# RWKV phase: a new interleaving schedule for the per-pair preparation loop, and a different engine for zeroing the block-diagonal tiles

A Trainium2 kernel in Tile, reviewed for correctness before it was run.

## The reference

~~~python
import math
import jax
import jax.numpy as jnp
from jax import lax
import numpy as np
D_MODEL = 1024
BATCH = 1
SEQ = 512
DEPTH = 2
N_MIXERS = 4
EPS = 1e-6
MACARON_W = 0.5
D_FF = 2816
ROPE_BASE = 10000.0
REL_BUCKETS = 32
REL_MAX_DIST = 128
MLA_HEADS = 16
MLA_Q_RANK = 384
MLA_KV_RANK = 256
MLA_NOPE = 64
MLA_ROPE = 32
MLA_V = 64
MLA_Q_BLOCK = 128
RWKV_HEAD = 64
RWKV_HEADS = D_MODEL // RWKV_HEAD
RWKV_DECAY_LORA = 64
RWKV_A_LORA = 64
RWKV_GATE_LORA = 160
RWKV_GN_EPS = 64e-5
MOBA_HEADS = 16
MOBA_HEAD_DIM = D_MODEL // MOBA_HEADS
MOBA_BLOCK = 256
MOBA_TOPK = 3
MOBA_Q_CHUNK = 32
RET_HEADS = 4
RET_DK = D_MODEL // RET_HEADS
RET_DV = 2 * D_MODEL // RET_HEADS
RET_CHUNK = 128
RET_GN_EPS = 1e-5
kernel_name = 'hybrid_mla_rwkv7_moba_retnet_macaron_adaln'
def _rmsnorm(x, g):
    xf = x.astype(jnp.float32)
    y = xf * lax.rsqrt(jnp.mean(xf * xf, axis=-1, keepdims=True) + EPS)
    return (y * g.astype(jnp.float32)).astype(x.dtype)
def _modulate(x, g, shift, scale):
    return _rmsnorm(x, g) * (1 + scale[:, None, :]) + shift[:, None, :]
def _groupnorm_heads(y, w, b, eps):
    B, S, H, N = y.shape
    yf = y.astype(jnp.float32)
    mu = jnp.mean(yf, axis=-1, keepdims=True)
    var = jnp.mean(jnp.square(yf - mu), axis=-1, keepdims=True)
    yn = ((yf - mu) * lax.rsqrt(var + eps)).reshape(B, S, H * N)
    return yn * w.astype(jnp.float32) + b.astype(jnp.float32)
def _swiglu(h, w_in, w_out):
    gt, up = jnp.split(h @ w_in, 2, axis=-1)
    return (jax.nn.silu(gt) * up) @ w_out
def _rope_tables(seq, dim):
    inv = ROPE_BASE ** (-jnp.arange(0, dim, 2, dtype=jnp.float32) / dim)
    ang = jnp.arange(seq, dtype=jnp.float32)[:, None] * inv[None, :]
    return jnp.cos(ang), jnp.sin(ang)
def _apply_rope(x, cos, sin):
    half = x.shape[-1] // 2
    x1 = x[..., :half].astype(jnp.float32)
    x2 = x[..., half:].astype(jnp.float32)
    c = cos[None, :, None, :]
    s = sin[None, :, None, :]
    return jnp.concatenate([x1 * c - x2 * s, x1 * s + x2 * c], axis=-1).astype(x.dtype)
def _t5_bucket(dist):
    n = jnp.maximum(dist, 0)
    max_exact = REL_BUCKETS // 2
    nf = jnp.maximum(n, max_exact).astype(jnp.float32)
    large = max_exact + (jnp.log(nf / max_exact) / math.log(REL_MAX_DIST / max_exact)
                         * (REL_BUCKETS - max_exact)).astype(jnp.int32)
    large = jnp.minimum(large, REL_BUCKETS - 1)
    return jnp.where(n < max_exact, n, large)
def _dense_causal_attention(q, k, v):
    B, S, H, dq = q.shape
    dv = v.shape[-1]
    nq = S // MLA_Q_BLOCK
    qb = q.reshape(B, nq, MLA_Q_BLOCK, H, dq).transpose(1, 0, 3, 2, 4)
    kpos = jnp.arange(S)
    def one_block(args):
        qi, bi = args
        s = jnp.einsum('bhqd,bkhd->bhqk', qi, k).astype(jnp.float32)
        qpos = bi * MLA_Q_BLOCK + jnp.arange(MLA_Q_BLOCK)
        s = jnp.where(kpos[None, :] <= qpos[:, None], s, -jnp.inf)
        p = jax.nn.softmax(s, axis=-1).astype(v.dtype)
        return jnp.einsum('bhqk,bkhd->bqhd', p, v)
    o = lax.map(one_block, (qb, jnp.arange(nq)))
    return o.transpose(1, 0, 2, 3, 4).reshape(B, S, H * dv)
def _mla_mixer(h, w_in, q_norm, w_uq, kv_norm, w_ukv, w_out):
    B, S, _ = h.shape
    H = MLA_HEADS
    cq, ckv, k_rope = jnp.split(h @ w_in, [MLA_Q_RANK, MLA_Q_RANK + MLA_KV_RANK], axis=-1)
    q = (_rmsnorm(cq, q_norm) @ w_uq).reshape(B, S, H, MLA_NOPE + MLA_ROPE)
    kv = (_rmsnorm(ckv, kv_norm) @ w_ukv).reshape(B, S, H, MLA_NOPE + MLA_V)
    cos, sin = _rope_tables(S, MLA_ROPE)
    q = jnp.concatenate([q[..., :MLA_NOPE], _apply_rope(q[..., MLA_NOPE:], cos, sin)], axis=-1)
    k_rope = jnp.broadcast_to(_apply_rope(k_rope[:, :, None, :], cos, sin), (B, S, H, MLA_ROPE))
    k = jnp.concatenate([kv[..., :MLA_NOPE], k_rope], axis=-1)
    v = kv[..., MLA_NOPE:]
    o = _dense_causal_attention(q * (MLA_NOPE + MLA_ROPE) ** -0.5, k, v)
    return o @ w_out
def _rwkv7_mixer(h, mu, w_rkv, w0, wd1, wd2, a0, wa1, wa2, wg1, wg2, k_k, k_a, r_k, gn_w, gn_b, w_out):
    B, S, D = h.shape
    H, N = RWKV_HEADS, RWKV_HEAD
    xx = jnp.pad(h, ((0, 0), (1, 0), (0, 0)))[:, :-1] - h
    xs = h[:, :, None, :] + xx[:, :, None, :] * mu
    rkv = jnp.einsum('bsnd,nde->bsne', xs[:, :, :3], w_rkv)
    r, k, v = rkv[:, :, 0], rkv[:, :, 1], rkv[:, :, 2]
    xw, xa, xg = xs[:, :, 3], xs[:, :, 4], xs[:, :, 5]
    w = -jax.nn.softplus(-(w0 + jnp.tanh(xw @ wd1) @ wd2)) - 0.5
    decay = jnp.exp(-jnp.exp(w.astype(jnp.float32)))
    a = jax.nn.sigmoid((a0 + (xa @ wa1) @ wa2).astype(jnp.float32))
    g = jax.nn.sigmoid(xg @ wg1) @ wg2
    kk = (k * k_k).astype(jnp.float32).reshape(B, S, H, N)
    kk = kk / jnp.maximum(jnp.sqrt(jnp.sum(kk * kk, axis=-1, keepdims=True)), 1e-12)
    k_mod = k.astype(jnp.float32) * (1 + (a - 1) * k_a.astype(jnp.float32))
    def heads(t):
        return t.astype(jnp.float32).reshape(B, S, H, N)
    r_h, k_h, v_h, a_h, w_h = heads(r), heads(k_mod), heads(v), heads(a), heads(decay)
    def tm(t):
        return t.transpose(1, 0, 2, 3)
    def step(state, inp):
        r_t, w_t, k_t, v_t, ka_t, kb_t = inp
        sa = jnp.einsum('bhvk,bhk->bhv', state, ka_t)
        state = (state * w_t[:, :, None, :] + sa[..., None] * kb_t[:, :, None, :]
                 + v_t[..., None] * k_t[:, :, None, :])
        return state, jnp.einsum('bhvk,bhk->bhv', state, r_t)
    state0 = jnp.zeros((B, H, N, N), jnp.float32)
    _, y = lax.scan(step, state0, (tm(r_h), tm(w_h), tm(k_h), tm(v_h), tm(-kk), tm(kk * a_h)))
    y = y.transpose(1, 0, 2, 3)
    yn = _groupnorm_heads(y, gn_w, gn_b, RWKV_GN_EPS)
    bonus = (jnp.sum(r_h * k_h * r_k.astype(jnp.float32), axis=-1, keepdims=True) * v_h).reshape(B, S, D)
    return ((yn + bonus) * g.astype(jnp.float32)).astype(h.dtype) @ w_out
def _moba_mixer(h, w_in, rel_table, w_out):
    B, S, _ = h.shape
    H, dh, BLK, QC = MOBA_HEADS, MOBA_HEAD_DIM, MOBA_BLOCK, MOBA_Q_CHUNK
    qkv = (h @ w_in).reshape(B, S, 3, H, dh)
    q = qkv[:, :, 0].transpose(0, 2, 1, 3) * dh ** -0.5
    k = qkv[:, :, 1].transpose(0, 2, 1, 3)
    v = qkv[:, :, 2].transpose(0, 2, 1, 3)
    nb = -(-S // BLK)
    K = min(MOBA_TOPK, nb)
    pad = nb * BLK - S
    kb = jnp.pad(k, ((0, 0), (0, 0), (0, pad), (0, 0))).reshape(B, H, nb, BLK, dh)
    vb = jnp.pad(v, ((0, 0), (0, 0), (0, pad), (0, 0))).reshape(B, H, nb, BLK, dh)
    kmean = jnp.mean(kb.astype(jnp.float32), axis=3)
    table_t = rel_table.astype(jnp.float32).T
    nc = S // QC
    qc = q.reshape(B, H, nc, QC, dh).transpose(2, 0, 1, 3, 4)
    b_ix = jnp.arange(B)[:, None, None, None]
    h_ix = jnp.arange(H)[None, :, None, None]
    blk_ids = jnp.arange(nb)
    offs = jnp.arange(BLK)
    def chunk(args):
        qi, ci = args
        start = ci * QC
        qpos = start + jnp.arange(QC)
        own = start // BLK
        gate = jnp.einsum('bhqd,bhnd->bhqn', qi.astype(jnp.float32), kmean)
        gate = jnp.where(blk_ids < own, gate, -jnp.inf)
        top_s, top_i = lax.top_k(gate, K)
        valid = jnp.isfinite(top_s)
        k_sel = kb[b_ix, h_ix, top_i]
        v_sel = vb[b_ix, h_ix, top_i]
        pos_sel = top_i[..., None] * BLK + offs
        bias_sel = table_t[h_ix[..., None], _t5_bucket(qpos[:, None, None] - pos_sel)]
        s_sel = jnp.einsum('bhqd,bhqjkd->bhqjk', qi, k_sel).astype(jnp.float32) + bias_sel
        s_sel = jnp.where(valid[..., None], s_sel, -jnp.inf).reshape(B, H, QC, K * BLK)
        k_own = lax.dynamic_index_in_dim(kb, own, axis=2, keepdims=False)
        v_own = lax.dynamic_index_in_dim(vb, own, axis=2, keepdims=False)
        dist_own = qpos[:, None] - (own * BLK + offs)[None, :]
        s_own = jnp.einsum('bhqd,bhkd->bhqk', qi, k_own).astype(jnp.float32) + table_t[:, _t5_bucket(dist_own)]
        s_own = jnp.where(dist_own >= 0, s_own, -jnp.inf)
        p = jax.nn.softmax(jnp.concatenate([s_sel, s_own], axis=-1), axis=-1).astype(v.dtype)
        p_sel = p[..., :K * BLK].reshape(B, H, QC, K, BLK)
        p_own = p[..., K * BLK:]
        return (jnp.einsum('bhqjk,bhqjkd->bhqd', p_sel, v_sel)
                + jnp.einsum('bhqk,bhkd->bhqd', p_own, v_own))
    o = lax.map(chunk, (qc, jnp.arange(nc)))
    o = o.transpose(1, 0, 3, 2, 4).reshape(B, S, H * dh)
    return o @ w_out
def _retnet_mixer(h, w_in, gn_w, gn_b, w_out):
    B, S, D = h.shape
    H, DK, DV, C = RET_HEADS, RET_DK, RET_DV, RET_CHUNK
    q, k, v, g = jnp.split(h @ w_in, [D, 2 * D, 4 * D], axis=-1)
    cos, sin = _rope_tables(S, DK)
    q = _apply_rope(q.reshape(B, S, H, DK), cos, sin).astype(jnp.float32)
    k = _apply_rope(k.reshape(B, S, H, DK) * DK ** -0.5, cos, sin).astype(jnp.float32)
    v = v.reshape(B, S, H, DV).astype(jnp.float32)
    log_gamma = jnp.log1p(-jnp.exp2(-5.0 - jnp.arange(H, dtype=jnp.float32)))
    idx = jnp.arange(C, dtype=jnp.float32)
    diff = idx[:, None] - idx[None, :]
    dmask = jnp.where(diff >= 0, jnp.exp(jnp.maximum(diff, 0.0)[None] * log_gamma[:, None, None]), 0.0)
    zeta = jnp.exp((C - 1 - idx)[None, :] * log_gamma[:, None])
    xi = jnp.exp((idx + 1)[None, :] * log_gamma[:, None])
    gamma_c = jnp.exp(C * log_gamma)
    nc = S // C
    def chunks(t):
        return t.reshape(B, nc, C, H, t.shape[-1]).transpose(1, 0, 3, 2, 4)
    def step(R, inp):
        qc, kc, vc = inp
        inner = jnp.einsum('bhnd,bhmd->bhnm', qc, kc) * dmask
        o = (jnp.einsum('bhnm,bhme->bhne', inner, vc)
             + jnp.einsum('bhnd,bhde->bhne', qc, R) * xi[None, :, :, None])
        R = gamma_c[None, :, None, None] * R + jnp.einsum('bhmd,hm,bhme->bhde', kc, zeta, vc)
        return R, o
    R0 = jnp.zeros((B, H, DK, DV), jnp.float32)
    _, o = lax.scan(step, R0, (chunks(q), chunks(k), chunks(v)))
    o = o.transpose(1, 0, 3, 2, 4).reshape(B, S, H, DV)
    yn = _groupnorm_heads(o, gn_w, gn_b, RET_GN_EPS)
    return (jax.nn.silu(g.astype(jnp.float32)) * yn).astype(h.dtype) @ w_out
def setup_inputs(seed: int = 0) -> dict:
    key = jax.random.key(seed)
    ks = iter(jax.random.split(key, 48))
    f32 = jnp.float32
    def nrm(shape, scale):
        return scale * jax.random.normal(next(ks), shape, f32)
    def uni(shape, lo, hi):
        return jax.random.uniform(next(ks), shape, f32, lo, hi)
    D = D_MODEL
    n_mla, n_rwkv, n_moba, n_ret = [len(range(m, DEPTH, N_MIXERS)) for m in range(N_MIXERS)]
    gate_offset = jnp.zeros((3,), f32).at[2].set(1.0)
    return {
        'x': nrm((BATCH, SEQ, D), 1.0),
        'c': nrm((BATCH, D), 1.0),
        'ada_w': nrm((DEPTH, D, 9 * D), 0.2 * D ** -0.5),
        'ada_b': (nrm((DEPTH, 3, 3, D), 0.02) + gate_offset[None, None, :, None]).reshape(DEPTH, 9 * D),
        'norm_g': 1.0 + nrm((DEPTH, 3, D), 0.05),
        'ffn_w_in': nrm((DEPTH, 2, D, 2 * D_FF), D ** -0.5),
        'ffn_w_out': nrm((DEPTH, 2, D_FF, D), D_FF ** -0.5),
        'final_g': 1.0 + nrm((D,), 0.05),
        'rel_table': nrm((REL_BUCKETS, MOBA_HEADS), 0.5),
        'mla_w_in': nrm((n_mla, D, MLA_Q_RANK + MLA_KV_RANK + MLA_ROPE), D ** -0.5),
        'mla_q_norm': 1.0 + nrm((n_mla, MLA_Q_RANK), 0.05),
        'mla_w_uq': nrm((n_mla, MLA_Q_RANK, MLA_HEADS * (MLA_NOPE + MLA_ROPE)), MLA_Q_RANK ** -0.5),
        'mla_kv_norm': 1.0 + nrm((n_mla, MLA_KV_RANK), 0.05),
        'mla_w_ukv': nrm((n_mla, MLA_KV_RANK, MLA_HEADS * (MLA_NOPE + MLA_V)), MLA_KV_RANK ** -0.5),
        'mla_w_out': nrm((n_mla, MLA_HEADS * MLA_V, D), (MLA_HEADS * MLA_V) ** -0.5),
        'rwkv_mu': uni((n_rwkv, 6, D), 0.0, 1.0),
        'rwkv_w_rkv': nrm((n_rwkv, 3, D, D), D ** -0.5),
        'rwkv_w0': uni((n_rwkv, D), -6.5, -1.5),
        'rwkv_wd1': nrm((n_rwkv, D, RWKV_DECAY_LORA), D ** -0.5),
        'rwkv_wd2': nrm((n_rwkv, RWKV_DECAY_LORA, D), 0.5 * RWKV_DECAY_LORA ** -0.5),
        'rwkv_a0': nrm((n_rwkv, D), 0.1),
        'rwkv_wa1': nrm((n_rwkv, D, RWKV_A_LORA), D ** -0.5),
        'rwkv_wa2': nrm((n_rwkv, RWKV_A_LORA, D), RWKV_A_LORA ** -0.5),
        'rwkv_wg1': nrm((n_rwkv, D, RWKV_GATE_LORA), D ** -0.5),
        'rwkv_wg2': nrm((n_rwkv, RWKV_GATE_LORA, D), RWKV_GATE_LORA ** -0.5),
        'rwkv_k_k': 0.85 + nrm((n_rwkv, D), 0.05),
        'rwkv_k_a': 1.0 + nrm((n_rwkv, D), 0.05),
        'rwkv_r_k': nrm((n_rwkv, RWKV_HEADS, RWKV_HEAD), 0.1),
        'rwkv_gn_w': 1.0 + nrm((n_rwkv, D), 0.05),
        'rwkv_gn_b': nrm((n_rwkv, D), 0.02),
        'rwkv_w_out': nrm((n_rwkv, D, D), D ** -0.5),
        'moba_w_in': nrm((n_moba, D, 3 * D), D ** -0.5),
        'moba_w_out': nrm((n_moba, D, D), D ** -0.5),
        'ret_w_in': nrm((n_ret, D, 6 * D), D ** -0.5),
        'ret_gn_w': 1.0 + nrm((n_ret, 2 * D), 0.05),
        'ret_gn_b': nrm((n_ret, 2 * D), 0.02),
        'ret_w_out': nrm((n_ret, 2 * D, D), (2 * D) ** -0.5),
    }
def reference(x, c, ada_w, ada_b, norm_g, ffn_w_in, ffn_w_out, final_g, rel_table,
              mla_w_in, mla_q_norm, mla_w_uq, mla_kv_norm, mla_w_ukv, mla_w_out,
              rwkv_mu, rwkv_w_rkv, rwkv_w0, rwkv_wd1, rwkv_wd2, rwkv_a0, rwkv_wa1, rwkv_wa2,
              rwkv_wg1, rwkv_wg2, rwkv_k_k, rwkv_k_a, rwkv_r_k, rwkv_gn_w, rwkv_gn_b, rwkv_w_out,
              moba_w_in, moba_w_out, ret_w_in, ret_gn_w, ret_gn_b, ret_w_out):
    B = x.shape[0]
    c_act = jax.nn.silu(c)
    for i in range(DEPTH):
        mods = (c_act @ ada_w[i] + ada_b[i]).reshape(B, 3, 3, D_MODEL)
        h = _modulate(x, norm_g[i, 0], mods[:, 0, 0], mods[:, 0, 1])
        x = x + MACARON_W * mods[:, 0, 2][:, None, :] * _swiglu(h, ffn_w_in[i, 0], ffn_w_out[i, 0])
        h = _modulate(x, norm_g[i, 1], mods[:, 1, 0], mods[:, 1, 1])
        kind, j = i % N_MIXERS, i // N_MIXERS
        if kind == 0:
            y = _mla_mixer(h, mla_w_in[j], mla_q_norm[j], mla_w_uq[j], mla_kv_norm[j], mla_w_ukv[j], mla_w_out[j])
        elif kind == 1:
            y = _rwkv7_mixer(h, rwkv_mu[j], rwkv_w_rkv[j], rwkv_w0[j], rwkv_wd1[j], rwkv_wd2[j], rwkv_a0[j],
                             rwkv_wa1[j], rwkv_wa2[j], rwkv_wg1[j], rwkv_wg2[j], rwkv_k_k[j], rwkv_k_a[j],
                             rwkv_r_k[j], rwkv_gn_w[j], rwkv_gn_b[j], rwkv_w_out[j])
        elif kind == 2:
            y = _moba_mixer(h, moba_w_in[j], rel_table, moba_w_out[j])
        else:
            y = _retnet_mixer(h, ret_w_in[j], ret_gn_w[j], ret_gn_b[j], ret_w_out[j])
        x = x + mods[:, 1, 2][:, None, :] * y
        h = _modulate(x, norm_g[i, 2], mods[:, 2, 0], mods[:, 2, 1])
        x = x + MACARON_W * mods[:, 2, 2][:, None, :] * _swiglu(h, ffn_w_in[i, 1], ffn_w_out[i, 1])
    return _rmsnorm(x, final_g)
_drawn_inputs = setup_inputs
def setup_inputs(seed=0):
    import zlib
    import numpy as np
    out = dict(_drawn_inputs(seed))
    spreads = {}
    factors = {'mla_q_norm': 6.148,
     'mla_kv_norm': 3.437,
     'rwkv_wd1': 5.061,
     'rwkv_wd2': 4.999,
     'rwkv_a0': 3.709,
     'rwkv_gn_w': 8.082,
     'rwkv_gn_b': 20.651,
     'rwkv_k_k': 3.536}
    for name, (base, spread) in spreads.items():
        noise = np.random.default_rng([zlib.crc32(name.encode()), seed]).standard_normal(out[name].shape)
        drawn = base * np.exp(spread * noise) if base else spread * noise
        out[name] = jnp.asarray(drawn.astype(out[name].dtype))
    for name, factor in factors.items():
        out[name] = (out[name] * factor).astype(out[name].dtype)
    return out
~~~

## The kernel before

This version passed the check below.

Parts that the change does not touch are left out, as marked.

~~~python
import itertools
from contextlib import ExitStack
import numpy as np
import concourse.bass as bass
import concourse.tile as tile
from concourse import mybir
from concourse._compat import with_exitstack
F32 = mybir.dt.float32
F32R = mybir.dt.float32r
BF16 = mybir.dt.bfloat16
I32 = mybir.dt.int32
AF = mybir.ActivationFunctionType
ALU = mybir.AluOpType
AX = mybir.AxisListType
P = 128
S = 512
SH = S // 2
D = 1024
KT = D // P
NF = 22
NH = 11
NS = 4
GROUPS = (0, 3), (3, 7), (7, 8)
ORDER1 = {0: "kvfvfvkf", 1: "kvfgvfgvkggf", 6: "kvfgvfgkggfz", 7: "AfvggfvgBgfti", 8: "gvgvP0g1Tv0gv1010vCD01"}
ORDER2 = ("0", "1", "0e", "1e", "0e", "e1", "e0", "1e", "0", "1e", "0e", "1", "0e", "", "1", "")
NP = 8
KS = 4
THREE = (0, 0), (0, 1), (1, 0)
EPS = 1e-6
TAGS = {"t": 22, "u": 4, "s": 18, "k": 2, "A": 2, "B": 2, "C": 2, "D": 2}
MLA_ORDER = "sesreqkrvqsvsevqrevrqvvqwovv", "ssleveqvqrrsvqvservqveqrkkvov"
HALF = (slice(0, SH), slice(SH, S))
class _Norm:
    def __init__(self, kern, l, s, kind, tail, srcs=()):
        self.srcs, self.w = srcs, []
        self.k, self.kind, self.tail, self.acc, self.first = kern, kind, tail, None, None
        self.ready, self.sq, self.parts = 0, {}, {0: [], 1: []}
        if kind == "final":
            self.A, self.B = kern.final_g, None
        else:
            kern.mods_until(kern.AB, (l, s))
            self.A, self.B = kern.AB[l, s]
        self.h = None
    def pre(self, k):
        kern, nc = self.k, self.k.nc
        sq = kern.t("sq")
        nc.scalar.activation(sq, kern.x[k], AF.Square)
        if self.acc is None:
            self.acc = sq
        else:
            nc.gpsimd.tensor_tensor(self.acc, self.acc, sq, op=ALU.add)
    def square(self, k, hf):
        if hf == 0:
            self.sq[k] = self.k.t("sqh")
        sq = self.sq[k][:, HALF[hf]]
        self.k.nc.scalar.activation(sq, self.k.x[k][:, HALF[hf]], AF.Square)
        if k == self.tail[-1]:
            self.parts[hf].append(sq)
        else:
            acc = self.acc[:, HALF[hf]]
            self.k.nc.gpsimd.tensor_tensor(acc, acc, sq, op=ALU.add)
    def half(self, hf):
        for k in self.tail:
            self.square(k, hf)
        self.sums(hf)
        self.scale(hf)
    def sums(self, hf):
        self.r = self.k.rstd([self.acc[:, HALF[hf]]] + self.parts[hf], D, 2)
    def scale(self, hf):
        kern, nc = self.k, self.k.nc
        if self.h is None:
            self.h = [kern.hl("h", "t") if self.kind == "split" else kern.t("o", F32) for k in range(KT)]
        hs = HALF[hf]
        rb = kern.rows(self.r, 2)
        for k in range(KT):
            x = kern.x[k][:, hs]
            if self.kind == "final":
                o = self.h[k][:, hs]
                nc.vector.scalar_tensor_tensor(o, x, self.A[:, k:k + 1], rb, op0=ALU.mult, op1=ALU.mult)
                (nc.sync, nc.scalar)[k % 2 * hf].dma_start(kern.out[k, :, hs], o)
                continue
            t = kern.t("hn")[:, :SH]
            nc.vector.scalar_tensor_tensor(t, x, self.A[:, k:k + 1], rb, op0=ALU.mult, op1=ALU.mult)
            b = self.B[:, k:k + 1]
            hi, lo = self.h[k]
            nc.scalar.activation(hi[:, hs], t, AF.Identity, bias=b)
            nc.vector.scalar_tensor_tensor(lo[:, hs], t, b, hi[:, hs], op0=ALU.add, op1=ALU.subtract)
    def mixed(self, hf):
        kern, nc = self.k, self.k.nc
        if self.h is None:
            pairs = [kern.t2("h", F32, "t") for _ in range(KT // 2)]
            self.h = [pairs[k // 2][:, k % 2] for k in range(KT)]
            pairs = [kern.t2("xx", F32, "t") for _ in range(KT // 2)]
            self.xx = [pairs[k // 2][:, k % 2] for k in range(KT)]
            self.xs = [kern.hl("xs", "t" if k < 3 else "s") for k in range(KT)]
        hs = HALF[hf]
        b = max(hs.start, 1)
        ps = kern.rows(self.r, 2)
        rb = kern.t("rb")[:, :SH]
        nc.scalar.activation(rb, ps, AF.Copy)
        yield
        m = {}
        for i in range(KT + 4):
            if i < KT:
                h, xx, x = self.h[i], self.xx[i], kern.x[i][:, hs]
                t = kern.t("hn")[:, :SH]
                nc.vector.tensor_tensor(t, x, rb, op=ALU.mult)
                nc.scalar.activation(h[:, hs], t, AF.Identity, scale=self.A[:, i:i + 1], bias=self.B[:, i:i + 1])
                nc.gpsimd.tensor_tensor(xx[:, b:hs.stop], h[:, b - 1:hs.stop - 1], h[:, b:hs.stop], op=ALU.subtract)
                if hf == 0:
                    nc.gpsimd.tensor_scalar(xx[:, 0:1], h[:, 0:1], -1.0, None, op0=ALU.mult)
                yield
            if 3 <= i < KT + 3:
                k = i - 3
                if k % 2 == 0:
                    two = kern.t("xm")
                m[k] = two[:, HALF[k % 2]]
                nc.vector.scalar_tensor_tensor(m[k], self.xx[k][:, hs], kern.mu[:, 0, k:k + 1], self.h[k][:, hs],
                                               op0=ALU.mult, op1=ALU.add)
                nc.scalar.activation(self.xs[k][0][:, hs], m[k], AF.Copy)
                yield
            if i >= 4:
                hi, lo = self.xs[i - 4]
                nc.vector.tensor_tensor(lo[:, hs], m[i - 4], hi[:, hs], op=ALU.subtract)
                self.ready = i - 3
                yield
    def mix(self, n, k, t, pool=False):
        nc, mu = self.k.nc, self.k.mu[:, n, k:k + 1]
        if pool:
            nc.scalar.activation(t, self.xx[k], AF.Copy, scale=mu)
            nc.gpsimd.tensor_tensor(t, t, self.h[k], op=ALU.add)
        else:
            nc.vector.scalar_tensor_tensor(t, self.xx[k], mu, self.h[k], op0=ALU.mult, op1=ALU.add)
class _Engine:
    def __init__(self, tc, engine, after=None):
        self.tc, self.engine, self.after = tc, engine, after
    def __getattr__(self, name):
        op = getattr(self.engine, name)
        def call(*args, **kw):
            self.tc.keep_in_program_order(op(*args, **kw))
            if self.after:
                self.after()
        return call
class _InOrder:
    def __init__(self, tc, after):
        self.nc = tc.nc
        self.tensor, self.scalar, self.gpsimd = (_Engine(tc, getattr(tc.nc, e)) for e in ("tensor", "scalar", "gpsimd"))
        self.vector = _Engine(tc, tc.nc.vector, after)
    def __getattr__(self, name):
        return getattr(self.nc, name)
class _Weights:
    def __init__(self, kern, srcs):
        self.k, self.srcs, self.raw, self.ready = kern, list(srcs), [], []
        for _ in range(3):
            self.load()
    def load(self):
        if self.srcs:
            src, n = self.srcs.pop(0)
            self.raw.append((self.k.wraw(src.rearrange("p (k f) -> p k f", f=P), n), n))
    def split(self):
        if self.raw:
            self.ready.append(self.k.wsplit(*self.raw.pop(0)))
            self.load()
    def get(self):
        return self.ready.pop(0)
class _Kernel:
    def __init__(self, ctx, tc, a, out):
        self.tc, self.nc, self.a, self.out = tc, tc.nc, a, out
        self.const = ctx.enter_context(tc.tile_pool(name="const", bufs=1))
        self.gp = ctx.enter_context(tc.tile_pool(name="gp", bufs=1))
        self.wp = ctx.enter_context(tc.tile_pool(name="wp", bufs=1))
        self.sm = ctx.enter_context(tc.tile_pool(name="sm", bufs=4))
        self.dp = ctx.enter_context(tc.tile_pool(name="dp", bufs=1, space=bass.MemoryType.DRAM))
        self.pp = ctx.enter_context(tc.tile_pool(name="pp", bufs=1, space=bass.MemoryType.PSUM))
        self.n = 0
        self.filler = iter(())
    def t(self, name, dt=F32):
        self.n += 1
        return self.gp.tile([P, S], dt, name=f"{name}_{self.n}", tag="s", bufs=TAGS["s"])
    def t2(self, name, dt=F32, tag="t"):
        self.n += 1
        return self.gp.tile([P, 2, S], dt, name=f"{name}_{self.n}", tag=tag, bufs=TAGS[tag])
    def hl(self, name, tag="t"):
        if tag == "s":
            return self.t(name + "h", F32R), self.t(name + "l", F32R)
        t = self.t2(name, F32R, tag)
        return t[:, 0], t[:, 1]
    def ps(self, name, tag):
        self.n += 1
        return self.pp.tile([P, S], F32, name=f"{name}_{self.n}", tag=tag, bufs=TAGS[tag])
    def small(self, name, shape, dt=F32, bufs=4):
        self.n += 1
        return self.sm.tile(list(shape), dt, name=f"{name}_{self.n}", tag=name, bufs=bufs)
    def dram(self, name, shape):
        return self.dp.tile(list(shape), F32, name=name)
    def wraw(self, src, n):
        self.n += 1
        raw = self.wp.tile([P, 8, P], F32, name=f"wraw_{self.n}", tag="wraw", bufs=3)
        self.nc.sync.dma_start(raw[:, :n], src)
# ... lines 200 to 206 left out
    def whigh(self, raw, n):
        wh = self.wp.tile([P, 8, P], F32R, name=f"wh_{self.n}", tag="wh", bufs=3)
        wl = self.wp.tile([P, 8, P], F32R, name=f"wl_{self.n}", tag="wl", bufs=3)
# ... lines 210 to 289 left out
    def mod_steps(self, l, s, part):
        nc = self.nc
        j0, j1 = (0, 16) if part == 0 else (16, 24)
        m = self.const.tile([P, j1 - j0], F32, name=f"mod_{l}_{s}_{part}")
# ... lines 294 to 301 left out
        if part == 0:
            A = self.const.tile([P, KT], F32, name=f"A_{l}_{s}")
# ... lines 304 to 310 left out
    def pump(self, n=1):
        for _ in range(n):
            if next(self.mod_work, self) is self:
                break
    def mods_until(self, done, key):
        while key not in done:
            next(self.mod_work)
    def add_x(self, m, ps, g, sl=slice(0, S)):
        x = self.x[m][:, sl]
        self.nc.vector.scalar_tensor_tensor(x, ps[:, sl], g[:, m:m + 1], x, op0=ALU.mult, op1=ALU.add)
    def down(self, chunks, act, key, nxt=None, tail=(), pump=1, tags="ABC"):
        self.mods_until(self.gate, key)
        g = self.gate[key]
        total = sum(n for _, n in chunks(0))
        def tile_of(m, sl):
# ... lines 326 to 362 left out
    def tail_in_order(self, chunks, act, g, total, nxt, tail):
# ... lines 364 to 367 left out
        W = nxt.W = _Weights(self, chunks(m)[::-1] + [(w, KT) for w in rest])
# ... lines 369 to 451 left out
    def mla(self, norm, nxt):
        nc, a = self.nc, self.a
        H = 16
# ... lines 455 to 493 left out
        NB = 2
# ... lines 495 to 565 left out
        V = {}
# ... lines 567 to 586 left out
        def scores(hd):
# ... lines 588 to 614 left out
            def scales():
                for qt in reversed(range(4)):
                    rc, pt = self.small("rc", [P, 1], bufs=8), prob[hd][qt]
                    nc.vector.reciprocal(rc, sm[qt])
                    nc.gpsimd.tensor_tensor(pt, pt, rc.to_broadcast([P, (qt + 1) * P]), op=ALU.mult)
                    yield
            return products(), exps(), scales()
# ... lines 622 to 705 left out
    def rwkv(self, norm, nxt):
        nc, a = self.nc, self.a
        c = self.const
        vec = c.tile([P, 7, KT], F32, name="rw_vec")
        nc.sync.dma_start(vec, a["rwkv_vec"])
        k_k, k_a, r_k, gn_w, gn_b = (vec[:, i] for i in range(5))
        cm = c.tile([P, 6, P], F32, name="rw_cm")
# ... lines 713 to 715 left out
        hsel = c.tile([P, 2], F32, name="rw_hsel")
        nc.sync.dma_start(hsel, a["rwkv_hsel"])
        rest = c.tile([P, KT], F32, name="rw_rest")
# ... lines 719 to 788 left out
        def ones_ext():
            hi, lo = self.hl("l", "t")
            free.gpsimd.memset(hi[64:P].bitcast(F32), 1.0)
            free.gpsimd.memset(lo[64:P].bitcast(F32), 0.0)
            return hi, lo
        def low(n, x, do):
# ... lines 795 to 860 left out
            nc.scalar.activation(av[m], p, AF.Sigmoid)
        ard = self.dram("ard", (KT, P, 2 * S))
        rd = self.dram("rd", (KT, P, S))
        kd = self.dram("kd", (KT, P, S))
        rkd = self.dram("rkd", (KT, P, S))
        du = self.dram("du", (3, 64, 2, 32, 32))
        dl = self.dram("dl", (3, 64, 32, 32))
        dt = self.dram("dt", (3, 64, 2, 32, 32))
        dlo = self.dram("dlo", (3, 64, 32, 32))
        gc = {}
        def spread(src8, scale=1.0):
            ex = self.t("ex")
            nc.scalar.activation(ex.rearrange("p (h f) -> p h f", h=8), src8.unsqueeze(2).to_broadcast([P, 8, 64]),
                                 AF.Copy, scale=scale)
            return ex
        def units(t):
            return t.rearrange("p a (c f) -> p (a c) f", f=P)
        e8 = lambda t: t.rearrange("p (c f) -> p c f", c=8)
        def turned(src, dst):
            for i in range(4):
                q = slice(i * P, (i + 1) * P)
                tr(dst[:, q], src[:, q], self.ident)
        def head_sums(src, dst, mm=nc.tensor.matmul):
            for i in range(4):
                mm(dst[:, 2 * i:2 * i + 2], src[:, i * P:(i + 1) * P], hsel, start=True, stop=True)
        Bbs = [units(self.t2("Bb")) for _ in range(2)]
        for t in Bbs:
            nc.gpsimd.memset(t, 0.0)
        class Pair:
            pass
        pairs = {m: Pair() for m in range(KT)}
        def values():
            v = None
            for m in range(KT):
                ps = self.ps("pr", "A")
                w = W.get()
                W.split()
                products(ps, w, xs, range(4))
                yield
                if m:
                    values_turned(m - 1, v)
                products(ps, w, xs, range(4, 6))
                yield
                products(ps, w, xs, range(6, 8))
                v = self.t("v")
                nc.scalar.activation(v, ps, AF.Copy)
                nc.sync.dma_start(vd[m], v)
                yield
            values_turned(m, v)
            yield
        def values_turned(m, v):
            tm = self.t("tm").rearrange("p (i h f) -> p i h f", i=4, h=2)
            token_major(v, tm, "D")
            nc.sync.dma_start(vtd[m].rearrange("(i p) f -> p i f", p=P), tm.rearrange("p i h f -> p i (h f)"))
        def keys(m):
            f = pairs[m]
            f.kf = self.t("kf")
            nc.sync.dma_start(f.kf, kfd[m])
            yield
            f.kk, f.sq = self.t("kk"), self.t("sq")
            nc.scalar.activation(f.kk, f.kf, AF.Copy, scale=k_k[:, m:m + 1])
            nc.scalar.activation(f.sq, f.kk, AF.Square)
            yield
        def feat(m):
            f, col = pairs[m], slice(m, m + 1)
            ss = self.ps("ss", "B")
            head_sums(f.sq, ss, mm)
            cum = self.ps("cum", "B")
            for tt in range(4):
                mm(cum[:, tt * P:(tt + 1) * P], sig[m // 4][tt][:, (m % 4) * P:(m % 4 + 1) * P], tri,
                   start=True, stop=True)
            v8 = self.small("v8", [P, 8])
            nc.vector.tensor_scalar(v8, ss[:, 0:8], 1e-24, None, op0=ALU.max)
            f.G, f.Gi, f.km = self.t("G"), self.t("Gi"), self.t("km")
            nc.scalar.activation(f.G, cum, AF.Exp)
            nc.scalar.activation(f.Gi, cum, AF.Exp, scale=-1.0)
            nc.scalar.activation(f.km, av[m], AF.Identity, scale=k_a[:, col], bias=rest[:, col])
            ex = spread(self.rsqrt(v8, 8), -1.0)
            gc[m] = self.small("gc", [P, 8], bufs=8)
            nc.vector.tensor_copy(gc[m], e8(f.G)[:, :, 63])
            f.AR, ag = self.t2("AR"), self.t("ag")
            nc.gpsimd.tensor_tensor(ag, av[m], f.Gi, op=ALU.mult)
            nc.gpsimd.tensor_tensor(f.AR[:, 1], rv[m], f.G, op=ALU.mult)
            yield
            nc.vector.tensor_tensor(f.km, f.km, f.kf, op=ALU.mult)
            nc.gpsimd.tensor_tensor(f.kf, rv[m], f.km, op=ALU.mult)
            nc.sync.dma_start(rkd[m], f.kf)
            nc.gpsimd.tensor_tensor(f.km, f.km, f.Gi, op=ALU.mult)
            nc.sync.dma_start(kd[m], f.km)
            yield
            rn = self.ps("rn", "A")
            turned(ex, rn)
            nc.vector.tensor_tensor(f.kk, f.kk, rn, op=ALU.mult)
            nc.vector.scalar_tensor_tensor(f.sq, f.kk, -1.0, ag, op0=ALU.mult, op1=ALU.mult)
            f.Bb = Bbs[m % 2]
            for hh in range(2):
                r = slice(hh * 64, hh * 64 + 64)
                nc.scalar.activation(f.Bb[r, :, r], e8(f.sq)[r], AF.Copy)
            kk8, G8, A8 = e8(f.kk), e8(f.G), e8(f.AR[:, 0])
            nc.gpsimd.tensor_tensor(A8[:, :, 1:64], kk8[:, :, 1:64], G8[:, :, 0:63], op=ALU.mult)
            nc.gpsimd.tensor_copy(A8[:, :, 0:1], kk8[:, :, 0:1])
            nc.sync.dma_start(ard[m].rearrange("p (i f) -> p i f", i=2), f.AR)
            yield
        def gram(m):
            f = pairs[m]
            LT, MB = self.t("LT"), self.t("MB")
            LT8 = e8(LT)
            for hf in range(2):
                cs = slice(hf * 4, hf * 4 + 4)
                gp4 = self.ps("gram", "C").rearrange("p (c f) -> p c f", c=4)
                for c in range(4):
                    mm(gp4[:, c].rearrange("p (i f) -> p i f", i=2), f.Bb[:, hf * 4 + c],
                       f.AR[:, :, (hf * 4 + c) * 64:(hf * 4 + c + 1) * 64], start=True, stop=True)
                nc.vector.tensor_tensor(LT8[:, cs], gp4[:, :, 0:64], bc4(strict, 64), op=ALU.mult)
                nc.vector.tensor_tensor(e8(MB)[:, cs], gp4[:, :, 64:P], bc4(incl, 64), op=ALU.mult)
            g, pl, last = group(m)
            for hh in range(2):
                u = slice(pl * 16 + hh * 8, pl * 16 + hh * 8 + 8)
                for b in range(2):
                    r, q = (slice(i + b * 32, i + b * 32 + 32) for i in (hh * 64, 0))
                    nc.sync.dma_start(du[g, u, b].rearrange("c j t -> j c t"), LT8[r, :, q])
                nc.sync.dma_start(dl[g, u].rearrange("c j t -> j c t"), LT8[hh * 64:hh * 64 + 32, :, 32:64])
            if last:
                inverse[g] = solve(g)
                if g < 2:
                    next(inverse[g])
            nc.sync.dma_start(rd[m], MB)
            yield
            self.n += 1
            bak = self.gp.tile([P, 4, 2, 3, 64], F32, name=f"bak_{self.n}", tag="k", bufs=TAGS["k"])
            token_major(f.km, bak[:, :, :, 2], "D")
            yield
            token_major(f.AR[:, 0], bak[:, :, :, 1], "D")
            yield
            token_major(f.sq, bak[:, :, :, 0], "C")
            for hh in range(2):
                for c2 in range(2):
                    nc.sync.dma_start(bakd[m, hh, :, :, c2],
                                      bak[c2 * 64:c2 * 64 + 64, :, hh].rearrange("j i s f -> j i (s f)"))
            yield
        def group(m):
            g = next(g for g, (b, e) in enumerate(GROUPS) if b <= m < e)
            return g, m - GROUPS[g][0], m == GROUPS[g][1] - 1
        def solve(g):
            square = lambda n, tag="t": self.t2(n, F32, tag).rearrange("p a (i j) -> p (a i) j", j=32)
            units = 16 * (GROUPS[g][1] - GROUPS[g][0])
            n2 = 2 * units
            L, U, T = square("L")[0:units], square("U", "u")[0:n2], square("T", "u")[0:n2]
            nc.gpsimd.memset(T, 0.0)
            nc.gpsimd.memset(T.rearrange("p i j -> p (i j)")[:, 0:1024:33], 1.0)
            nc.sync.dma_start(L, dl[g, 0:units])
            nc.sync.dma_start(U, du[g, 0:units].rearrange("u b j t -> (u b) j t"))
            yield
            tt = (nc.gpsimd if g else nc.vector).tensor_tensor
            for j in range(31):
                n = 31 - j
                w = self.small("w", [P, 256], bufs=2)[0:n2, 0:n * (j + 1)].rearrange("p (i m) -> p i m", i=n)
                tt(w, U[:, j, j + 1:32].unsqueeze(2).to_broadcast([n2, n, j + 1]),
                                        T[:, j, 0:j + 1].unsqueeze(1).to_broadcast([n2, n, j + 1]), op=ALU.mult)
                yield
                t = T[:, j + 1:32, 0:j + 1]
                tt(t, t, w, op=ALU.add)
                if j == 12:
                    Lc = square("Lc")[0:units]
                    nc.scalar.activation(Lc, L.rearrange("p j i -> p i j"), AF.Copy)
                    nc.sync.dma_start(dlo[g, 0:units], Lc)
                if j < 30:
                    yield
            nc.sync.dma_start(dt[g, 0:units].rearrange("u b i j -> (u b) i j"), T)
            yield
        blocks = {}
        def block(name, p, n):
            key = name, p % n
            if key not in blocks:
                blocks[key] = units(self.t2(name))
                nc.gpsimd.memset(blocks[key], 0.0)
            return blocks[key]
        def load(p):
            f = Pair()
            f.Kb, f.VT, f.AT, f.Td, f.Lo = (block(n, p, 3 if n == "VT" else 2) for n in ("Kb", "VT", "AT", "Td", "Lo"))
            f.AR, f.R, f.MK = self.t2("AR"), self.t2("R"), units(self.t2("MK"))
            nc.sync.dma_start(f.AR, ard[p].rearrange("p (i f) -> p i f", i=2))
            for hh in range(2):
                r = slice(hh * 64, hh * 64 + 64)
                nc.sync.dma_start(f.Kb[r, :, r], e8(kd[p])[r])
            return f
        def load_rest(p, f):
            tok = lambda t: t[p].rearrange("(c j) f -> j c f", c=8)
            self.n += 1
            f.bak = self.gp.tile([P, 8, 3, 64], F32, name=f"bak_{self.n}", tag="k", bufs=TAGS["k"])
            nc.sync.dma_start(f.bak.rearrange("p c s f -> p (c s f)"), bakd[p].rearrange("h j i c f -> (h j) (i c f)"))
            nc.sync.dma_start(f.R[:, 0], rd[p])
            for hh in range(2):
                r = slice(hh * 64, hh * 64 + 64)
                nc.sync.dma_start(f.VT[r, :, r], tok(vtd)[:, :, r])
        def place(f):
            copy = lambda dst, src: nc.scalar.activation(dst, src, AF.Copy)
            copy(e8(f.R[:, 1]), f.bak[:, :, 0])
            yield
            copy(f.MK[:, :, 64:P], f.bak[:, :, 2])
            yield
            for hh in range(2):
                r = slice(hh * 64, hh * 64 + 64)
                copy(f.AT[r, :, r], f.bak[r, :, 1])
                yield
        def load_inverse(p, f):
            g, pl, _ = group(p)
            for hh in range(2):
                u = slice(pl * 16 + hh * 8, pl * 16 + hh * 8 + 8)
                for b in range(2):
                    r = slice(hh * 64 + b * 32, hh * 64 + b * 32 + 32)
                    nc.sync.dma_start(f.Td[r, :, r], dt[g, u, b].rearrange("c i j -> i c j"))
                nc.sync.dma_start(f.Lo[hh * 64 + 32:hh * 64 + 64, :, hh * 64:hh * 64 + 32],
                                  dlo[g, u].rearrange("c i j -> i c j"))
        def pre(f):
            AR, Kb, Td, Lo, AT, MK = f.AR, f.Kb, f.Td, f.Lo, f.AT, f.MK
            R = f.R.rearrange("p i (c f) -> p c i f", f=64)
            four = lambda t: t.rearrange("p (c f) -> p c f", c=4)
            def each(w, x, name, tag):
                ps = self.ps(name, tag)
                for c in range(4):
                    mm(ps[:, c * P:(c + 1) * P], w[:, c], x[:, c], start=True, stop=True)
                return ps
            def steps(hf):
                cs, tag = slice(hf * 4, hf * 4 + 4), "C"
                A1, A2, TM, LK, LKT = (self.t(n) for n in ("A1", "A2", "TM", "LK", "LKT"))
                gp4 = four(self.ps("gram2", tag))
                for c in range(4):
                    q = slice((hf * 4 + c) * 64, (hf * 4 + c + 1) * 64)
                    mm(gp4[:, c].rearrange("p (i f) -> p i f", i=2), Kb[:, hf * 4 + c], AR[:, :, q],
                       start=True, stop=True)
                yield
                nc.vector.tensor_tensor(LK.rearrange("p (c h f) -> p c h f", c=4, h=2),
                                        gp4[:, :, 0:64].unsqueeze(2).to_broadcast([P, 4, 2, 64]),
                                        mlak.rearrange("p (h f) -> p h f", h=2).unsqueeze(1)
                                        .to_broadcast([P, 4, 2, 64]), op=ALU.mult)
                nc.vector.tensor_tensor(MK[:, cs, 0:64], gp4[:, :, 64:P], bc4(incl, 64), op=ALU.mult)
                yield
                lt = self.ps("lkt", tag)
                for c in range(4):
                    tr(lt[:, c * P:(c + 1) * P], LK[:, c * P:(c + 1) * P], self.ident)
                yield
                nc.scalar.activation(LKT, lt, AF.Copy)
                yield
                a1 = self.ps("a1", tag)
                for c in range(4):
                    mm(four(a1)[:, c].rearrange("p (i f) -> p i f", i=2), Td[:, hf * 4 + c], R[:, hf * 4 + c],
                       start=True, stop=True)
                yield
                nc.scalar.activation(A1, a1, AF.Copy)
                yield
                a2 = each(Lo[:, cs], four(A1), "a2", tag)
                yield
                nc.scalar.activation(A2, a2, AF.Copy)
                yield
                a3 = each(Td[:, cs], four(A2), "a3", tag)
                yield
                nc.vector.tensor_tensor(TM, a3, A1, op=ALU.add)
                yield
                q1 = four(each(four(LKT), four(TM), "q1", tag))
                yield
                nc.vector.tensor_tensor(MK[:, cs], q1, MK[:, cs], op=ALU.add)
                yield
                q2 = four(each(AT[:, cs], four(TM), "q2", tag))
                yield
                nc.vector.tensor_tensor(R[:, cs, 0], q2[:, :, 0:64],
                                        AR[:, 1, HALF[hf]].rearrange("p (c f) -> p c f", c=4), op=ALU.add)
                nc.vector.tensor_tensor(R[:, cs, 1], q2[:, :, 64:P], bc4(eye, 64), op=ALU.add)
                yield
            return [steps(hf) for hf in range(2)]
        def chain(p, f):
            f.y = self.t("y")
            ST = None
            for hf in range(2):
                ys = self.ps("ys", "A")
                for ci in range(4):
                    c = hf * 4 + ci
                    q, qs = slice(ci * P, (ci + 1) * P), slice(ci * P + 64, ci * P + P)
                    mm(ys[:, q], f.VT[:, c], f.MK[:, c], start=True, stop=c == 0)
                    if c:
                        mm(ys[:, q].rearrange("p (i f) -> p i f", i=2), ST, f.R[:, :, c * 64:(c + 1) * 64],
                           start=False, stop=True)
                    if c < 7:
                        sb = self.small("sb", [P, P])
                        nc.vector.tensor_tensor(sb.rearrange("p (h f) -> p h f", h=2),
                                                ys[:, qs].unsqueeze(1).to_broadcast([P, 2, 64]),
                                                mbd.rearrange("p (h f) -> p h f", h=2), op=ALU.mult)
                    yield
                    if c < 7:
                        SN = turn[:, q]
                        tr(SN, sb, self.ident)
                        ST = self.small("st", [P, P])
                        nc.scalar.activation(ST, SN, AF.Copy, scale=gc[p][:, c:c + 1])
                    if ci == 3:
                        nc.scalar.activation(f.y[:, HALF[hf]].rearrange("p (c f) -> p c f", c=4),
                                             ys.rearrange("p (c f) -> p c f", c=4)[:, :, 0:64], AF.Copy)
                    yield
        def post(p, y):
            v, rk = self.t("v"), self.t("rk")
            nc.sync.dma_start(rk, rkd[p])
            nc.sync.dma_start(v, vd[p])
            raw = self.wraw(a["rwkv_g2"][p].rearrange("p (k f) -> p k f", f=P), 2)
            return post_steps(p, y, v, rk, raw)
        def post_steps(p, y, v, rk, raw):
            col = slice(p, p + 1)
            mr = self.small("sb", [P, P])
            nc.vector.tensor_scalar(mr, mbd, r_k[:, col], None, op0=ALU.mult)
            mean = self.ps("mean", "D")
            mm(mean, m64, y, start=True, stop=True)
            yield
            nc.vector.tensor_tensor(y, y, mean, op=ALU.subtract)
            sq = self.t("sq")
            nc.scalar.activation(sq, y, AF.Square)
            yield
            bb = self.ps("bb", "D")
            mm(bb, mr, rk, start=True, stop=True)
            yield
            nc.vector.tensor_tensor(v, v, bb, op=ALU.mult)
            wg = self.wsplit(raw, 2)
            yield
            vs = self.ps("vs", "D")
            head_sums(sq, vs, mm)
            yield
            v8 = self.small("v8", [P, 8])
            nc.vector.tensor_scalar(v8, vs[:, 0:8], 1.0 / 64, 64e-5, op0=ALU.mult, op1=ALU.add)
            root = self.rsqrt_steps(v8, 8)
            yield
            for _ in range(3):
                next(root)
                yield
                yield
            ex = spread(next(root))
            yield
            yield
            rb = self.ps("rb", "D")
            turned(ex, rb)
            yield
            nc.vector.scalar_tensor_tensor(y, y, gn_w[:, col], rb, op0=ALU.mult, op1=ALU.mult)
            nc.vector.tensor_tensor(v, y, v, op=ALU.add)
            yield
            g = self.ps("g", "D")
            for k in range(2):
                self.mm3(g, wg[0][:, k], wg[1][:, k], sg[k], k == 0, k == 1)
            yield
            nc.vector.scalar_tensor_tensor(v, v, gn_b[:, col], g, op0=ALU.add, op1=ALU.mult)
            o[p] = self.split(v, "o", "u" if p in (0, 1, 5, 6) else "t")
            yield
        pending = []
        def settle():
            for g in pending:
                next(g, None)
# ... lines 1212 to 1220 left out
        for i in range(KT + 1):
            work = {"v": vs, "k": keys(i + 1) if i + 1 < KT else none,
                    "f": feat(i) if i < KT else none, "g": gram(i - 1) if 0 < i <= KT else none}
            if i == 8:
                halves = work["0"], work["1"] = pre(tiles[0])
            for n, x in enumerate(ORDER1.get(i, ORDER1[1])):
                if n == 0 and i == 4:
                    self.filler = inverse[0]
# ... lines 1229 to 1290 left out
    def setup(self):
# ... lines 1292 to 1299 left out
        self.cact = c.tile([P, D], F32, name="cact")
        nc.sync.dma_start(self.cact, bass.AP(tensor=a["c"].tensor, offset=a["c"].offset, ap=[[0, P], [1, D]]))
        self.ident = c.tile([P, P], F32, name="ident")
        nc.gpsimd.dma_start(self.ident, a["ident"])
        self.ada_b = c.tile([P, 2, 72], F32, name="ada_b")
        nc.gpsimd.dma_start(self.ada_b, a["ada_b"])
        self.norm_g = c.tile([P, 2, 3, KT], F32, name="norm_g")
        nc.gpsimd.dma_start(self.norm_g, a["norm_g"])
        self.final_g = c.tile([P, KT], F32, name="final_g")
        nc.gpsimd.dma_start(self.final_g, a["final_g"])
        self.mu = c.tile([P, 6, KT], F32, name="rw_mu")
        nc.gpsimd.dma_start(self.mu, a["rwkv_mu"])
        self.ones = c.tile([P, 1], F32, name="ones")
        nc.vector.memset(self.ones, 1.0)
    def start(self):
        nc, a, c = self.nc, self.a, self.const
        norm = _Norm.__new__(_Norm)
        A, B, m = (c.tile([P, n], F32, name=name) for name, n in (("A_0_0", KT), ("B_0_0", KT), ("mod_0_0_0", 16)))
        one_b = c.tile([P, KT], F32, name="one_b")
        nc.gpsimd.tensor_scalar(one_b, self.ada_b[:, 0, 8:16], 1.0, None, op0=ALU.add)
        def mods(k, part):
            for j in part:
# ... lines 1322 to 1353 left out
        def ahead(k):
            mods(k, (8 + k, k))
            t[k] = self.t("hn")
            nc.gpsimd.tensor_scalar(t[k], self.x[k], A[:, k:k + 1], None, op0=ALU.mult)
            nc.gpsimd.tensor_tensor(t[k], t[k], rb, op=ALU.mult)
        for k in range(KT):
            b = B[:, k:k + 1]
# ... lines 1361 to 1399 left out
def _blocks(w):
    K, M = w.shape
# ... lines 1402 to 1466 left out
def kernel(**inputs):
# ... lines 1468 to 1472 left out
    for name, v in lay.items():
        arrays[f"in_{name}_dram"] = v
        args[name] = nc.dram_tensor(f"in_{name}_dram", v.shape, mybir.dt.from_np(v.dtype), kind="ExternalInput").ap()
    out = nc.dram_tensor("out_0_dram", (KT, P, S), F32, kind="ExternalOutput").ap()
# ... lines 1477 to 1481 left out
~~~

## The change

The change retunes `ORDER1`, which interleaves the value products (`v`), key loads (`k`), feature steps (`f`), Gram steps (`g`) and the first tile's loads and pre-steps. Two value steps move out of trips 4 and 5 into trip 8. The zeroing letter `z` moves to the head of trip 6, `B` moves earlier in trip 7, and the `P`/`T`/`C`/`D` letters are re-spaced in trip 8. The zero fills in `block` go from GpSimd to VectorE, which relieves GpSimd and has the blocks ready earlier.

~~~diff
--- before.py
+++ after.py
@@ -20,9 +20,9 @@
 NF = 22
 NH = 11
 NS = 4
 GROUPS = (0, 3), (3, 7), (7, 8)
-ORDER1 = {0: "kvfvfvkf", 1: "kvfgvfgvkggf", 6: "kvfgvfgkggfz", 7: "AfvggfvgBgfti", 8: "gvgvP0g1Tv0gv1010vCD01"}
+ORDER1 = {0: "kvfvfvkf", 1: "kvfgvfgvkggf", 4: "kvfgvfgkggf", 5: "kvfgvfgkggf", 6: "zkvfgvfgkggf", 7: "AfvgBgfvggfti", 8: "gvgv0P1vg0v1vgT0v1v0101CD"}
 ORDER2 = ("0", "1", "0e", "1e", "0e", "e1", "e0", "1e", "0", "1e", "0e", "1", "0e", "", "1", "")
 NP = 8
 KS = 4
 THREE = (0, 0), (0, 1), (1, 0)
@@ -1032,9 +1032,9 @@
         def block(name, p, n):
             key = name, p % n
             if key not in blocks:
                 blocks[key] = units(self.t2(name))
-                nc.gpsimd.memset(blocks[key], 0.0)
+                nc.vector.memset(blocks[key], 0.0)
             return blocks[key]
         def load(p):
             f = Pair()
             f.Kb, f.VT, f.AT, f.Td, f.Lo = (block(n, p, 3 if n == "VT" else 2) for n in ("Kb", "VT", "AT", "Td", "Lo"))
~~~

## The check

The check is the build for the chip, then a run in the instruction-level simulator with its race detector on. The run must end, and the outputs must be finite and agree with the reference within bounds. The ways it can end:

A. it passes
B. a data race: two accesses to the same memory (SBUF, PSUM or DRAM) that nothing orders, a PSUM bank conflict among them
C. a semaphore race: a wait that different increments can meet, or an increment or clear that is not ordered with a wait and can change what the wait sees
D. deadlock or hang: instructions wait on each other for ever, whether the build finds the cycle, the simulator stops, or the run times out
E. NaN or inf turns up in an output or on the way
F. wrong values: finite, but they differ from the reference by more than the check allows
G. a read of memory that was never written or still holds another tile's data, or an access out of bounds
H. the build refuses the kernel: no space, an operand or instruction that the hardware rules do not allow, or a check of the builder such as low-precision accumulation
I. the chip stops the program with an error

## The review, before the run

The handlers of `z A B t i P T C D` lie in omitted lines. Their meaning is inferred here from `load`, `load_rest`, `place` and `load_inverse`.

**Generator counts.**
- `values()` yields 8·3 + 1 = 25 times. The old strings hold 3+15+2+2+5 = 27 `v`; the new ones hold 3+9+2+2+2+2+7 = 27. The last real step is the fifth `v` of trip 8, and two surplus steps remain, as before.
- `gram` needs four `g`, and every new string has four.
- `feat` needs three `f` and `keys` needs two `k`. Trips 4, 5 and 6 have both, and trip 7 has its three `f`.

**Order inside `pre`.**
- The first step needs only `Kb` and `AR`, so a `0` ahead of `P` reads nothing that `place` writes.
- `Td` and `R` are first read in step 5. That is the third `0` and third `1`, after both `P` and `T`.
- Step 5 precedes `C` and `D`, as in the old string. This is wrong only if `C` or `D` serve tile 0. `A`/`B` and `C`/`D` read naturally as `load`/`load_rest` of tiles 0 and 1, with the inverse loaded by one of `t`, `i` or `T`.

**PSUM.**
- `pr` stays open across trip boundaries in its own tag A bank; `rn` takes the other. Under the PSUM page of the Trainium skill, a starting matmul clears written-bits only in its own bank, so the longer group survives.
- Tag C in trip 8: `gram2` of both halves fills both banks. Both second steps read them out before the fourth `g` asks for C in `token_major(f.sq, ..., "C")`. No cycle.

**Tag `k`, two slots.** First writes now run gram(5), `load_rest(0)`, gram(6), gram(7). gram(7) comes before the `P` that frees tile 0's `bak`. It can take gram(6)'s slot, whose stores to `bakd` are emitted in trip 7. Slots come from a free pool, so this does not force a wait on `P`.

**Tag `t`, 22 slots: the tightest resource.** A plausible count at the head of trip 6:
- value inputs 8, last `av` pair 1, last `sig` pairs 2, `sg` 2, `Bbs` 2, AR(5) 1, and the first solve's `L` or `Lc` 1, giving 17;
- three zero blocks make 20, and AR(6) makes 21, which fits.

`L` and `Lc` together after AR(6) would be 22. `Lc` appears at about filler step 26, and trips 4 and 5 plus the memsets should pass that first.

In trip 7, `R`'s load at the earlier `B` may wait for a `t` slot. The last `av` pair is freed by the first `f`, which needs nothing from `R`. In trip 8 `MK` is first written while the value inputs still live: about 20 held, room for it. `C` comes after those inputs are released.

**Tag `s`, 18 slots.** The peak is about 15 (keys, feature, Gram, `v`, `tm`). Straddling a value over two trips adds no tile at the peak.

**Engine change.** `nc.vector.memset` goes through `_Engine`, so it is ordered on VectorE and also calls `after`. That advances the filler further. Trips 4 to 7 lose one `W.split()` and some value steps, but gain the memsets, so the first solve should end no later. Re-entry into the filler must already be guarded, because `solve(0)` itself issues vector operations. The DMAs into `Kb`, `VT`, `Td` and `Lo`, and the copies into `AT`, are ordered after the memset by tile tracking.

**DRAM and data.** `load_rest(0)` reads `vtd[0]`, `bakd[0]` and `rd[0]`, all written trips earlier. `vtd[7]` is written in trip 8, before ORDER2. `solve(1)` still begins after the first `f` of trip 7. Arithmetic is unchanged, and a zero fill is the same on either engine.

Least trusted: the early `z` in trip 6, where in-order vector memsets claim `t` slots while AR(5) and the solve's tile still live.

A 0.73, B 0.02, C 0.01, D 0.12, E 0.01, F 0.05, G 0.03, H 0.02, I 0.01

Forecast: A.

## The result

The version passed the check.

## An earlier try

An earlier version of this change produced NaN or inf:

~~~text
NonfiniteError: bakd_11849 has 196608 nan elements, 100%
~~~

From that version to this one:

~~~diff
--- before.py
+++ after.py
@@ -15,19 +15,19 @@
 P = 128
 S = 512
 SH = S // 2
 D = 1024
 KT = D // P
 NF = 22
 NH = 11
 NS = 4
 GROUPS = (0, 3), (3, 7), (7, 8)
-ORDER1 = {0: "kvfvfvkf", 1: "kvfgvfgvkggf", 4: "kvfgvfgkggf", 5: "kvfgvfgkggf", 6: "zkvfgvfgkggf", 7: "AfvgBgfvgfti", 8: "gvgv0P1vg0v1vgT0v1v0101CD"}
+ORDER1 = {0: "kvfvfvkf", 1: "kvfgvfgvkggf", 4: "kvfgvfgkggf", 5: "kvfgvfgkggf", 6: "zkvfgvfgkggf", 7: "AfvgBgfvggfti", 8: "gvgv0P1vg0v1vgT0v1v0101CD"}
 ORDER2 = ("0", "1", "0e", "1e", "0e", "e1", "e0", "1e", "0", "1e", "0e", "1", "0e", "", "1", "")
 NP = 8
 KS = 4
 THREE = (0, 0), (0, 1), (1, 0)
 EPS = 1e-6
 TAGS = {"t": 22, "u": 4, "s": 18, "k": 2, "A": 2, "B": 2, "C": 2, "D": 2}
 MLA_ORDER = "sesreqkrvqsvsevqrevrqvvqwovv", "ssleveqvqrrsvqvservqveqrkkvov"
 HALF = (slice(0, SH), slice(SH, S))
 class _Norm:
~~~

## Which parts matter

Each of these was run through the same check:

- the change without its part at lines 24 to 24 (from `ORDER1 = {0: "kvfvfvkf", 1: "kvfgvfgvkggf", 6: "kvfgvfgkggfz", 7: "Afv`) of the kernel before: passed the check
- the change without its part at lines 1036 to 1036 (from `nc.gpsimd.memset(blocks[key], 0.0)`) of the kernel before: passed the check

## Why

**What decides it: step counts per trip.** `ORDER1` is a string of letters, and most of them name a generator to advance. Two kinds of generator are mixed in `work`. `"v": vs` is one generator that lives through all nine trips. `"k": keys(i + 1)`, `"f": feat(i)` and `"g": gram(i - 1)` are made anew on every trip.

As far as the step count goes, a `v` can therefore move from one trip to another as long as the total holds; each pair's `vd` and `vtd` must still be written before they are loaded. `values()` yields 3·8 + 1 = 25 times. The new strings hold 3 + 9 + 2 + 2 + 2 + 2 + 7 = 27 `v`, the same total as before. Dropping a `v` from trips 4 and 5 loses nothing: 20 steps are done by the end of trip 7, and the fifth `v` of trip 8 is the 25th.

A `g` cannot move across trips. `gram` has four steps, and its stores to `bakd[m, hh, :, :, c2]` are only in the fourth, after `token_major(f.sq, bak[:, :, :, 0], "C")`. Every new string from trip 1 on has four `g`; trip 7 is `AfvgBgfvggfti`. `feat` gets its three `f` through trip 7 and `keys` its two `k` through trip 6.

**The earlier try.** It differs by one letter: trip 7 was `AfvgBgfvgfti`, with three `g`. In trip 7 the generator is `gram(6)`, so its fourth step never ran and `bakd[6]` was never stored.

The message fits: `bakd_11849 has 196608 nan elements, 100%`. The read `bakd[p].rearrange("h j i c f -> (h j) (i c f)")` covers one pair, 2·64·4·2·192 = 196608 elements. A whole pair was unwritten, not a part of one. The first step of `gram(6)` still ran, so the stores to `du`, `dl` and `rd` for that pair were issued. The pair number comes from counting letters; the message does not give it.

**The first tile's steps in trip 8.** The new string puts a `0` before `P`. That step reads only `Kb` and `AR`. The second step writes `MK[:, cs, 0:64]`, while `place` writes `f.MK[:, :, 64:P]`, so the two touch different columns.

`Td` and `R` are first read in the fifth step (`a1`). Those are the third `0` and third `1`, both after `P` and `T`. If `i` loads the inverse, a third `0` ahead of it would multiply by the zero fill and give finite wrong values. Not run.

**PSUM tag C, two banks.** Both `gram2` tiles are read out ahead of the fourth `g`, which asks for C.

**Tag `k`, two slots.** If `B` is `load_rest`, its `bak` now comes before that of `gram(6)`. The tile of `gram(7)` is first written before `P`, so it can take the slot that `gram(6)` gives back after its stores in trip 7. The build found no deadlock.

**The memset engine.** The zero fill has the same value on either engine, and Tile orders the later DMAs and copies into the block after it. Each part of the change also passed without the other, so neither depends on the other.

**Not settled.** The handlers of `z A B t i P T C D` are in omitted lines. No run shows how many of the 22 `t` slots are occupied at the early `z`; it shows only that they suffice. No run shows whether the version is faster.

## On a chip

The pass does not show whether moving the zero fill and re-spacing the letters saves time on a chip; nothing shown measures it. The path through `bakd` also rests there on the later DMA waiting for the completion semaphore of the earlier one, which the DMA page of the Trainium skill names as the only ordering available; Tile generates that wait and the simulator pass exercised it.

## The review in hindsight

The forecast was right. The deciding step was "`gram` needs four `g`, and every new string has four", together with the `v` total of 25 yields against 27 letters. The `g` count separates this version from the earlier try, where trip 7 had three `g`.

The review gave the counts three short bullets and spent more on slots. It did not say why the two counts have different rules: `vs` outlives the trip, while `gram(i - 1)` is rebuilt in `work`. It also did not say that the fourth step alone holds the `bakd` stores, so that a missing `g` means an unwritten pair.

Its least-trusted place, the early `z` in trip 6, caused no trouble. The 22-slot tally there is an estimate that no run confirms. "Re-entry into the filler must already be guarded" is likewise an inference rather than something read from a line.

## What to carry to other kernels

When a schedule string drives generators, count the steps that the letters of each kind give against the yields, and do it per trip for every generator that is rebuilt on each trip. Only a generator that lives across trips may have its steps moved between them, and each moved step must still come before whatever reads its result. Look at what the last step holds: here one missing letter dropped the only stores to a DRAM scratch slab, and it surfaced as a read that was 100% NaN. Match the element count in such a message to the shape of one slab to see how much went unwritten, and count letters to find which step was lost.
